# A change to a kernel

A Trainium2 kernel in Tile for eight cores. Each change is traced through the code before it is run; then its result is given, and at the end why.

## The inputs

From the reference program:

~~~python
D_MODEL = 1024
BATCH = 1
SEQ = 512
DEPTH = 2
CHUNK = 64
N_A_LAYERS = DEPTH // 2
N_B_LAYERS = DEPTH - N_A_LAYERS
EPS = 1e-6
RET_HEADS = 4
RET_DK = D_MODEL // RET_HEADS
RET_DV = 2 * RET_DK
RET_QK = RET_HEADS * RET_DK
RET_V = RET_HEADS * RET_DV
RET_IN = 2 * RET_QK + 2 * RET_V
ROPE_BASE = 10000.0
DIFF_HEAD_DIM = 64
DIFF_HEADS = D_MODEL // (2 * DIFF_HEAD_DIM)
DIFF_QK = DIFF_HEADS * 2 * DIFF_HEAD_DIM
DIFF_V = DIFF_HEADS * 2 * DIFF_HEAD_DIM
Q_BLOCK = 128
N_GROUPS = 4
EXPERTS_PER_GROUP = 4
N_EXPERTS = N_GROUPS * EXPERTS_PER_GROUP
TOP_K_IN_GROUP = 2
EXPERT_HIDDEN = D_MODEL
ROUTE_BLOCK = 128
kernel_name = 'yoco_retention_diffattn_hmoe_adaln'
_drawn_inputs = setup_float32
def setup_float32(seed: int = 0) -> dict:
    key = jax.random.key(0)
    ks = jax.random.split(key, 32)
    f32 = jnp.float32
    D = D_MODEL
    def nrm(k, shape, fan_in):
        return jax.random.normal(k, shape, f32) * (fan_in ** -0.5)
    def gain(k, shape):
        return 1.0 + 0.02 * jax.random.normal(k, shape, f32)
    def small(k, shape):
        return 0.01 * jax.random.normal(k, shape, f32)
    return {
        'x': jax.random.normal(ks[0], (BATCH, SEQ, D), f32),
        'c': jax.random.normal(ks[1], (BATCH, D), f32),
        'ada_w': nrm(ks[2], (DEPTH, D, 6 * D), D),
        'ada_b': small(ks[3], (DEPTH, 6 * D)),
        'norm_mix': gain(ks[4], (DEPTH, D)),
        'norm_ffn': gain(ks[5], (DEPTH, D)),
        'ret_w_in': nrm(ks[6], (N_A_LAYERS, D, RET_IN), D),
        'ret_gn': gain(ks[7], (N_A_LAYERS, RET_V)),
        'ret_w_out': nrm(ks[8], (N_A_LAYERS, RET_V, D), RET_V),
        'kv_ada_w': nrm(ks[9], (D, 2 * D), D),
        'kv_ada_b': small(ks[10], (2 * D,)),
        'kv_norm': gain(ks[11], (D,)),
        'kv_w': nrm(ks[12], (D, DIFF_QK + DIFF_V), D),
        'k_norm': gain(ks[13], (DIFF_HEAD_DIM,)),
        'diff_w_q': nrm(ks[14], (N_B_LAYERS, D, DIFF_QK), D),
        'q_norm': gain(ks[15], (N_B_LAYERS, DIFF_HEAD_DIM)),
        'diff_lam': 0.1 * jax.random.normal(ks[16], (N_B_LAYERS, 4, DIFF_HEAD_DIM), f32),
        'diff_subln': gain(ks[17], (N_B_LAYERS, 2 * DIFF_HEAD_DIM)),
        'diff_w_out': nrm(ks[18], (N_B_LAYERS, DIFF_V, D), DIFF_V),
        'moe_w_group': nrm(ks[19], (DEPTH, D, N_GROUPS), D),
        'moe_b_group': small(ks[20], (DEPTH, N_GROUPS)),
        'moe_w_expert': nrm(ks[21], (DEPTH, D, N_EXPERTS), D),
        'moe_b_expert': small(ks[22], (DEPTH, N_EXPERTS)),
        'moe_w1': nrm(ks[23], (DEPTH, N_EXPERTS, D, EXPERT_HIDDEN), D),
        'moe_w3': nrm(ks[24], (DEPTH, N_EXPERTS, D, EXPERT_HIDDEN), D),
        'moe_w2': nrm(ks[25], (DEPTH, N_EXPERTS, EXPERT_HIDDEN, D), EXPERT_HIDDEN),
    }
def setup_float32(seed=0):
    import zlib
    import numpy as np
    out = dict(_drawn_inputs(seed))
    spreads = {}
    factors = {'kv_ada_b': 3.821,
     'kv_norm': 6.432,
     'k_norm': 6.265,
     'q_norm': 8.0,
     'diff_lam': 2.876,
     'diff_subln': 4.726,
     'moe_b_group': 3.62,
     'moe_b_expert': 3.964}
    for name, (base, spread) in spreads.items():
        noise = np.random.default_rng([zlib.crc32(name.encode()), seed]).standard_normal(out[name].shape)
        drawn = base * np.exp(spread * noise) if base else spread * noise
        out[name] = jnp.asarray(drawn.astype(out[name].dtype))
    for name, factor in factors.items():
        out[name] = (out[name] * factor).astype(out[name].dtype)
    return out
def setup_inputs():
    return {k: jnp.asarray(v).astype(jnp.bfloat16) for k, v in setup_float32(0).items()}
~~~

## The kernel

This version passes the check below. Parts that the changes do not touch are left out, as marked.

~~~python
import math
import numpy as np
from concourse import mybir
import concourse.bass as bass
from concourse.kernels.custom_comms import mesh
G = [list(range(8))]
F32 = mybir.dt.float32
F16 = mybir.dt.float16
BF = mybir.dt.bfloat16
ALU = mybir.AluOpType
ACT = mybir.ActivationFunctionType
AX = mybir.AxisListType
EPS = 1e-6
D = 1024
T = 512
LI = 0.8 - 0.6 * math.exp(-0.3)
# ... lines 17 to 31 left out
def kernel(tc, ins, outs):
# ... lines 33 to 38 left out
    blk = np.zeros((128, 128), np.float32)
# ... lines 40 to 51 left out
    pid = nc.sync.partition_id()
    head = (pid >> 1) & 3
    V, S, PE, GP, SY = nc.vector, nc.scalar, nc.tensor, nc.gpsimd, nc.sync
    from contextlib import ExitStack
    es = ExitStack()
    K = es.enter_context(tc.sbuf_pool(name="K", bufs=1))
# ... lines 58 to 62 left out
    SY.dma_start(out=crow[:], in_=ins["c"][0].rearrange("(k p) -> k p", p=128))
    id32 = K.tile([128, 128], F32, name="id32")
    S.dma_start(out=id32[:], in_=id_d[:, :])
    W = {}
    WN = ["w1a", "w3a", "w1b", "w3b", "w2a", "w2b"]
    def wtile(nm, l):
        W[nm] = K.tile([128, 8, D], BF, name=nm + l, tag=nm)
        return W[nm]
    vh = pid & 1
    def wload(nm, l):
        src = ins["moe_" + nm[:2]]
        t = W[nm][:].rearrange("p k f -> p (k f)").rearrange("p (g f) -> p g f", g=2)
        for gg in range(2):
            e = head + 4 * (gg + (2 if nm[2] == "b" else 0))
            for q in range(2):
                if nm[1] == "2":
                    SY.dma_start(out=t[:, gg, 2048 * q:2048 * q + 2048].rearrange("p (k f) -> p k f", k=2),
                                 in_=src[l, bass.ds(e, 1), bass.ds(vh * 512 + 256 * q, 256), :].rearrange("a (k p) f -> p (a k) f", p=128))
                else:
                    SY.dma_start(out=t[:, gg, 2048 * q:2048 * q + 2048].rearrange("p (k f) -> p k f", k=4),
                                 in_=src[l, bass.ds(e, 1), 512 * q:512 * q + 512, bass.ds(vh * 512, 512)].rearrange("a (k p) f -> p (a k) f", p=128))
# ... lines 84 to 89 left out
    E1f = E1[:].rearrange("p k f -> p (k f)")
    wq, wk, wv, wg = (E1f[:, i * 2048:(i + 1) * 2048].rearrange("p (k f) -> p k f", k=8) for i in range(4))
    wB1 = wtile("w3b", "e")
    ada_w, ada_b = ins["ada_w"], ins["ada_b"]
    awv = [ada_w[l].rearrange("(k p) f -> p k f", p=128) for l in range(2)]
    kvav = ins["kv_ada_w"].rearrange("(k p) f -> p k f", p=128)
    SY.dma_start(out=wA, in_=awv[0][:, :, bass.ds(pid * 256, 256)])
    bA = K.tile([2, 128], BF, name="bA")
    SY.dma_start(out=bA[:], in_=ada_b[0:1, bass.ds(pid * 256, 256)].rearrange("a (j p) -> (a j) p", p=128))
    xs = K.tile([128, 4, D], BF, name="xs", tag="hk")
    for c in range(4):
        SY.dma_start(out=xs[:, c, :], in_=ins["x"][0, c * 128:(c + 1) * 128, :])
# ... lines 102 to 107 stand in the diff
    cos, sin, dec = E3[:, 4, :], E3[:, 5, :], E3[:, 6, :]
    id16 = K.tile([128, 128], F16, name="id16")
    V.tensor_copy(id16[:], id32[:])
    one1 = K.tile([1, 128], F32, name="one1")
    V.memset(one1[:], 1.0)
    mh = K.tile([128, 1], F32, name="mh")
    V.memset(mh[:], -0.5)
    epsc = K.tile([128, 1], F32, name="epsc")
    V.memset(epsc[:], EPS)
# ... lines 117 to 120 left out
    SAB = K.tile([128, 240], F16, name="SAB")
    V.memset(SAB[:], 0.0)
    def warm(n, out, rhs):
        for _ in range(n):
            PE.matmul(out, wz[:], rhs, start=True, stop=True)
    onesb = K.tile([128, 128], BF, name="onesb")
    V.memset(onesb[:], 1.0)
    def rsq(t, n):
        V.tensor_scalar(t, t, 1.0 / n, EPS, ALU.mult, ALU.add)
        GP.tensor_tensor(t, t, mh[0:t.shape[0], :].to_broadcast(list(t.shape)), ALU.pow)
    xcur = K.tile([128, T], F32, name="xcur")
    I16 = mybir.dt.int16
    pouti = K.tile([128, 4, 1026], I16, name="pout")
    pout = pouti[:].bitcast(F16)
    def a2a(dst, src):
        mesh.tile_mesh_alltoall_device(tc, dst, src, "R (S p) c f -> S (R p) c f", sizes=dict(c=4, p=16), replica_groups=G)
    def a2a_y(dst, src):
        mesh.tile_mesh_alltoall_device(tc, dst, src, "R (S p) c f -> S (c p) R f", sizes=dict(c=4, p=16), replica_groups=G)
    def ag(dst, src):
        mesh.tile_mesh_allgather_device(tc, dst, src, "R (h p) f -> S (R p) h f", sizes=dict(h=8, p=16), replica_groups=G)
    def ag_w(dst, src):
        mesh.tile_mesh_allgather_device(tc, dst, src, "R (c p) f -> S (R p) c f", sizes=dict(c=4, p=16), replica_groups=G)
    def own_rstd(nm, x, junk, pf):
        ss = K.tile([128, 1], F32, name=nm)
        S.activation(junk, x, ACT.Square, accum_out=ss[:])
        PE.matmul(pf, fold32, ss[:], start=True, stop=True)
        V.tensor_scalar(ss[:], pf, EPS, None, ALU.add)
# ... lines 148 to 176 stand in the diff
        S.copy(hT32[:].rearrange("p k t -> p (k t)"), pt)
        V.scalar_tensor_tensor(hw, xa, ss[:], rows[("sh2", l)][:], ALU.mult, ALU.add)
        hall = K.tile([128, 8, T], F16, name="hall%d" % l, tag="x16")
        ag(hall[:], hw)
        wr32, br32 = RC[l]
        pl = pw_[0:64, 0:20]
        for k in range(8):
            PE.matmul(pl, hT32[:, k % 4, 64 * (k // 4):64 * (k // 4) + 64], wr32[:, k, :], start=(k == 0), stop=(k == 7))
        lg = K.tile([64, 20], F32, name="lg%d" % l)
# ... lines 186 to 191 stand in the diff
    hT = K.tile([128, 8, T], F16, name="hT", tag="hT")
    colA = K.tile([128, 16], F32, name="colA")
    nmT = K.tile([128, 8], F32, name="nmT")
    a1 = K.tile([128, 8], F32, name="a1")
    ada0 = DR.tile([8, 4, 128], F32, name="ada0")
    ada1 = DR.tile([8, 8, 128], F32, name="ada1")
    def ada(AP, wt, bt, nb, tg):
# ... lines 199 to 203 left out
        V.tensor_reduce(ac[:], pa[:], AX.X, ALU.add)
        pr = AP.tile([nb, 128], F32, name="pr", tag=tg)
        PE.transpose(pr[:], ac[:], id32[:])
        rw = (K if nb == 8 else R).tile([nb, 128], F32, name="rw%d" % nb)
        V.tensor_tensor(rw[:], pr[:], bt[:], ALU.add)
        return rw
    with tc.psum_pool(name="AP", bufs=1) as AP:
        ca = R.tile([8, 128], F32, name="ca")
# ... lines 212 to 217 left out
        gA = R.tile([16, 128], F32, name="gA")
        mesh.tile_mesh_allgather_device(tc, gA[:], rA[:], "R j f -> S (R j) f", replica_groups=G)
        nm32 = R.tile([8, 128], F32, name="nm32")
        V.tensor_copy(nm32[:], nmr[:])
        pn = AP.tile([128, 8], F32, name="pn", tag="pc")
        PE.transpose(pn[:], nm32[:], id32[0:8, 0:8])
        V.tensor_copy(nmT[:], pn[:])
        ss = K.tile([128, 4], F32, name="ss")
        for c in range(4):
            jk = R.tile([128, D], F32, name="jk", tag=("sT", "o2")[c % 2])
            if c % 2:
# ... lines 229 to 240 stand in the diff
        pts = []
        for k in range(8):
            if k % 2 == 0:
                pt2 = AP.tile([128, 2, T], F16, name="pt%d" % k)
            for c in range(4):
                PE.transpose(pt2[:, k % 2, c * 128:(c + 1) * 128], x16[:, c, k * 128:(k + 1) * 128], id16[:])
            pts.append(pt2[:, k % 2, :])
        pg = AP.tile([128, 16], F32, name="pg", tag="pc")
        PE.transpose(pg[:], gA[:], id32[0:16, 0:16])
        V.tensor_copy(colA[:], pg[:])
# ... lines 251 to 257 stand in the diff
        pwm = AP.tile([128, T], F32, name="pwm", tag="pa")
        warm(5, pwm[:], hT[:, 0, :])
    rows = {}
    def load_row(l, n, dep=None):
        i = ["g1", "sh2", "sc2", "g2"].index(n)
        if (n, l) in (("g1", 0), ("g2", 0), ("g2", 1)):
            t = K.tile([128, D], F32, name="%s_%d" % (n, l), tag="g")
# ... lines 265 to 288 left out
                                 in_=ada1[r, j:j + n_, :].rearrange("j f -> (j f)").partition_broadcast(64))
                    b += n_
        rows[(n, l)] = t
        if n == "sc2":
            nf = K.tile([128, T], BF, name="nf%d" % l, tag="nf")
            for h in range(2):
# ... lines 295 to 303 stand in the diff
    GP.tensor_copy(wv[0:16, 0, 0:4], gA[:, 0:4])
    GP.tensor_copy(wg[0:16, 0, 0:4], gA[:, 0:4])
    SY.dma_start(out=cos, in_=cos_d[:, :])
    SY.dma_start(out=sin, in_=sin_d[:, :])
    SY.dma_start(out=wv, in_=win[:, :, bass.ds(pid * 256 + 2048, 256)])
    SY.dma_start(out=wB0, in_=awv[0][:, :, bass.ds(pid * 512 + 2048, 512)])
    bB0 = K.tile([4, 128], BF, name="bB0")
    SY.dma_start(out=bB0[:], in_=ada_b[0:1, bass.ds(pid * 512 + 2048, 512)].rearrange("a (j p) -> (a j) p", p=128))
    SY.dma_start(out=wg, in_=win[:, :, bass.ds(pid * 256 + 4096, 256)])
    gnr = K.tile([2, 128], BF, name="gnr")
    SY.dma_start(out=gnr[:], in_=ins["ret_gn"][0:1, bass.ds(pid * 256, 256)].rearrange("a (j p) -> (a j) p", p=128))
    SY.dma_start(out=dec, in_=dec_d[bass.ds(head, 1), :, :].rearrange("a p f -> (a p) f"))
    SY.dma_start(out=wo, in_=ins["ret_w_out"][0, bass.ds(pid * 256, 256), :].rearrange("(j p) f -> p j f", p=128))
    bB1 = K.tile([8, 128], BF, name="bB1")
# ... lines 318 to 328 stand in the diff
            SY.dma_start(out=xo16[64 * h + 16 * c:64 * h + 16 * c + 16, :],
                         in_=ins["x"][0, bass.ds(pid * 16 + c * 128, 16), 512 * h:512 * h + 512])
# ... lines 331 to 336 stand in the diff
            SY.dma_start(out=wr[:, l, :, 4:20], in_=ins["moe_w_expert"][l].rearrange("(k p) f -> p k f", p=128))
# ... lines 338 to 350 stand in the diff
    router_consts()
# ... lines 352 to 362 stand in the diff
        pgn = RP.tile([128, 2], F32, name="pgn", tag="ss")
        PE.transpose(pgn[:], gn32[:], id32[0:2, 0:2])
        gnT = K.tile([128, 2], F32, name="gnT")
        V.tensor_copy(gnT[:], pgn[:])
        qk = {}
        for nm, w in (("q", wq), ("k", wk)):
            ps = []
            for j in range(2):
                p = RP.tile([128, T], F32, name="p%d" % j, tag="p%d" % j)
                for k in range(8):
                    PE.matmul(p[:], w[:, k, j * 128:(j + 1) * 128], hT[:, k, :], start=(k == 0), stop=(k == 7))
                ps.append(p)
            r = R.tile([128, 2, T], F16, name=nm + "r")
            t1, t2, t3, t4 = (E3[:, i, :] for i in range(4))
            V.tensor_tensor(t1, ps[0][:], cos, ALU.mult)
            V.tensor_tensor(t2, ps[1][:], sin, ALU.mult)
            GP.tensor_tensor(r[:, 0, :], t1, t2, ALU.subtract)
            V.tensor_tensor(t3, ps[1][:], cos, ALU.mult)
            V.tensor_tensor(t4, ps[0][:], sin, ALU.mult)
            GP.tensor_tensor(r[:, 1, :], t3, t4, ALU.add)
            qk[nm] = r
        rB0 = ada(RP, wB0, bB0, 4, "ss")
        mesh.tile_mesh_allgather_device(tc, ada0[:], rB0[:], "R j f -> S R j f", replica_groups=G)
        late_early_loads()
        v16 = R.tile([128, 4, 256], F16, name="v16")
        for c in range(4):
            p = RP.tile([128, 256], F32, name="pv", tag="p%d" % (c % 2))
            for k in range(8):
                PE.matmul(p[:], hT[:, k, c * 128:(c + 1) * 128], wv[:, k, :], start=(k == 0), stop=(k == 7))
# ... lines 392 to 402 left out
        sT = R.tile([128, 4, T], F16, name="sT")
        for m in range(4):
            n = T - 128 * m
            p = RP.tile([128, T], F32, name="psc", tag="p2")
            for j in range(2):
                PE.matmul(p[:, 0:n], qk["k"][:, j, m * 128:(m + 1) * 128], qk["q"][:, j, m * 128:T], start=(j == 0), stop=(j == 1))
            V.tensor_tensor(sT[:, m, 0:n], p[:, 0:n], dec[:, 0:n], ALU.mult)
        yT = R.tile([128, 2, T], F16, name="yT", tag="kr")
        o2 = R.tile([128, 2, T], BF, name="o2")
        for j in range(2):
            p = RP.tile([128, T], F32, name="po", tag="p%d" % j)
            for m in range(4):
                PE.matmul(p[:, m * 128:T], v16[:, m, j * 128:(j + 1) * 128], sT[:, m, 0:T - 128 * m], start=(m == 0), stop=(m == 3))
            S.activation(o2[:, j, :], p[:], ACT.Square)
            V.scalar_tensor_tensor(yT[:, j, :], p[:], gnT[:, j:j + 1], gs[:, j, :], ALU.mult, ALU.mult)
        pss = RP.tile([128, 4], F32, name="pss", tag="ss")
# ... lines 419 to 421 left out
        V.tensor_copy(pouti[:, :, 1024:1026].bitcast(F32), pss[:].rearrange("p (c o) -> p c o", o=1))
        for c in range(4):
            for hf in range(2):
                p = RP.tile([128, T], F32, name="pw", tag="p%d" % hf)
                for j in range(2):
                    PE.matmul(p[:], yT[:, j, c * 128:(c + 1) * 128], wog[:, j, hf * 512:(hf + 1) * 512], start=(j == 0), stop=(j == 1))
                if hf == 0:
# ... lines 429 to 455 stand in the diff
        dg = K.tile([128, 4, 240], F16, name="dg")
        GP.memset(dg[:], 0.0)
        for h in range(4):
            V.tensor_scalar(dg[:, h, 112:128], SAB[:, 112:128], s4[:, h:h + 1], None, ALU.mult)
        for hf in range(2):
            for h in range(4):
                PE.matmul(pz[:], dg[:, h, 112 - 64 * hf - 16 * h:240 - 64 * hf - 16 * h], rb[:, h, hf * 512:(hf + 1) * 512], start=False, stop=(hf == 1 and h == 3))
        pf = RP.tile([128, 1], F32, name="pfm", tag="ss")
        pt_ = RP.tile([128, T], F32, name="ptm", tag="p1")
        pl_ = RP.tile([128, 20], F32, name="plm", tag="ss")
        hall0, lg0 = ffn_in(0, pz[:], pf[:], pt_[:], pl_, None, True)
# ... lines 467 to 469 left out
    def after_w0(dep):
        for nm in ("w1b", "w3b", "w2a", "w2b"):
            gate(wtile(nm, "0"), dep)
            wload(nm, 0)
    def mid0(dep):
# ... lines 475 to 477 left out
        mesh.tile_mesh_allgather_device(tc, ada1[:], rc[:], "R j f -> S R j f", replica_groups=G)
        env["L1"] = l1_prep(nc, ins, K, SY, V, S, PE, GP, ada1, id32, pid, blk, dep)
# ... lines 480 to 483 left out
    def after_w1(dep):
        for nm in ("w2a", "w2b"):
            gate(wtile(nm, "1"), dep)
            wload(nm, 1)
    env = dict(locals())
    moe(env, 0)
    wq, wk, wv, mc, qn32, _, mk, on, sub, nlam, l1_post = env["L1"]
    with tc.sbuf_pool(name="T1", bufs=1) as R, tc.psum_pool(name="QP", bufs=2) as RP:
# ... lines 492 to 498 stand in the diff
            if nm == "w2b":
                wo = wtile(nm, "o")
                gate(wo, x16[:, 0, 0:4])
                for q in range(4):
                    SY.dma_start(out=wo[:, 2 * q:2 * q + 2, :], in_=ins["diff_w_out"][0, 256 * q:256 * q + 256, :].rearrange("(k p) f -> p k f", p=128))
                continue
            t = wtile(nm, "1")
            gate(t, x16[:, 0, 0:4])
            wload(nm, 1)
        hT = K.tile([128, 8, T], F16, name="hT1", tag="hT")
        hk = K.tile([128, 8, T], F16, name="hk", tag="hk")
        for k in range(8):
            pt = RP.tile([128, T], F16, name="pt1", tag="p%d" % (k % 2))
            for c in range(4):
                PE.transpose(pt[:, c * 128:(c + 1) * 128], x16[:, (k // 4) * 4 + c, (k % 4) * 128:(k % 4 + 1) * 128], id16[:])
            if k in (1, 5):
                V.tensor_scalar(hk[:, k, :], pt[:], mc[:, 2, k:k + 1], mc[:, 3, k:k + 1], ALU.mult, ALU.add)
# ... lines 516 to 541 stand in the diff
            for k in range(8):
# ... lines 543 to 568 stand in the diff
            aT = R.tile([128, T], F16, name="aT", tag="aT", bufs=2)
            S.copy(aT[:, 0:n], pt[:, 0:n])
            po = RP.tile([128, 128], F32, name="po1", tag="p1")
            for j in range(i + 1):
# ... lines 573 to 594 stand in the diff
        for r in range(8):
            PE.transpose(pt[:, r, :], yb[:, r, :], id16[0:64, 0:64])
        V.tensor_copy(yT[:, :, 64:128], pt[:])
        p = RP.tile([128, T], F32, name="pz1", tag="p1")
# ... lines 599 to 605 stand in the diff
        pt_ = RP.tile([128, T], F32, name="ptm1", tag="p0")
        pl_ = RP.tile([128, 20], F32, name="plm1", tag="p2")
        env["hall1"], env["lg1"] = ffn_in(1, xcur[:], pf[:], pt_[:], pl_, None, False)
        load_row(1, "g2")
    moe(env, 1)
    ob = env["ob"]
    og = K.tile([128, 8, T], BF, name="og", tag="x16")
    ag(og[:], ob[:])
    for h in range(2):
        (SY, S)[h].dma_start(out=outs[0][0, :, h * T:(h + 1) * T].rearrange("(c q) d -> q c d", q=128), in_=og[:, 4 * h:4 * h + 4, :])
    es.close()
def l1_prep(nc, ins, K, SY, V, S, PE, GP, ada1, id32, pid, blk, dep):
    wq = K.tile([128, 8, 128], BF, name="wq1")
    wk = K.tile([128, 8, 128], BF, name="wk1")
    wv = K.tile([128, 8, 128], BF, name="wv1")
    adT = K.tile([32, 128], F32, name="adT")
    nr = K.tile([16, 128], BF, name="nr")
    GP.tensor_copy(nr[:, 0:4], dep[0:16, :])
    SY.dma_start(out=nr[0:8, :], in_=ins["norm_mix"][1].rearrange("(k p) -> k p", p=128))
    SY.dma_start(out=nr[8:16, :], in_=ins["kv_norm"].rearrange("(k p) -> k p", p=128))
    qn = K.tile([128, 2], BF, name="qn")
    GP.tensor_copy(qn[:], dep[:, 0:2])
    for hf in range(2):
        SY.dma_start(out=qn[hf * 64:(hf + 1) * 64, 0:1], in_=ins["q_norm"][0].rearrange("(p o) -> p o", o=1))
        SY.dma_start(out=qn[hf * 64:(hf + 1) * 64, 1:2], in_=ins["k_norm"].rearrange("(p o) -> p o", o=1))
    lamt = K.tile([128, 4, 64], BF, name="lamt")
    GP.tensor_copy(lamt[:, 0, 0:4], dep)
    SY.dma_start(out=lamt[:], in_=ins["diff_lam"][0].partition_broadcast(128))
    sub = K.tile([128, 128], BF, name="sub")
    SY.dma_start(out=sub[:], in_=ins["diff_subln"][0].partition_broadcast(128))
    kvw = ins["kv_w"].rearrange("(k p) f -> p k f", p=128)
    mk = K.tile([1, 128], BF, name="mk")
    GP.memset(mk[:], 0.0)
    GP.memset(mk[:, 0:64], -1e30)
    on = K.tile([1, T], BF, name="on")
    GP.memset(on[:], 0.0)
    GP.memset(on[:, T - 64:T], 1.0)
    if True:
        SY.dma_start(out=adT[0:4, :], in_=ada1[1, 2:6, :])
        SY.dma_start(out=adT[4:8, :], in_=ada1[2, 0:4, :])
        SY.dma_start(out=adT[8:14, :], in_=ada1[0, 0:6, :])
        SY.dma_start(out=adT[14:16, :], in_=ada1[1, 0:2, :])
# ... lines 648 to 650 left out
        SY.dma_start(out=wq[:], in_=ins["diff_w_q"][0].rearrange("(k p) f -> p k f", p=128)[:, :, bass.ds(pid * 128, 128)])
        SY.dma_start(out=wk[:], in_=kvw[:, :, bass.ds(pid * 128, 128)])
        SY.dma_start(out=wv[:], in_=kvw[:, :, bass.ds(pid * 128 + 1024, 128)])
    def post(RP, dep):
        pad = RP.tile([128, 32], F32, name="pad", tag="p0")
# ... lines 656 to 659 left out
        GP.tensor_copy(qn32[:], dep[:, 0:2])
        GP.tensor_copy(lp[:, 0, 0:4], dep)
        V.tensor_copy(nr32[:], nr[:])
        p = RP.tile([128, 16], F32, name="pnr", tag="p1")
# ... lines 664 to 666 left out
        for i in range(2):
            V.scalar_tensor_tensor(mc[:, 2 * i, :], pad[:, 16 * i:16 * i + 8], 1.0, nrc[:, 8 * i:8 * i + 8], ALU.add, ALU.mult)
            V.tensor_copy(mc[:, 2 * i + 1, :], pad[:, 16 * i + 8:16 * i + 16])
        V.tensor_scalar(qn32[:, 0:1], qn[:, 0:1], 0.125, None, ALU.mult)
        V.tensor_copy(qn32[:, 1:2], qn[:, 1:2])
        V.tensor_tensor(lp[:], lamt[:, 0:4:2, :], lamt[:, 1:4:2, :], ALU.mult)
        ls = K.tile([128, 2], F32, name="ls")
        V.tensor_reduce(ls[:], lp[:], AX.X, ALU.add)
# ... lines 675 to 684 stand in the diff
    trib, iot, iop, sel = RC["c"]
    I32 = mybir.dt.int32
    ET = mybir.EngineType
    with tc.sbuf_pool(name="M%d" % l, bufs=1) as M, tc.psum_pool(name="MP%d" % l, bufs=1) as MP:
# ... lines 689 to 694 stand in the diff
        gs = M.tile([64, 1], F32, name="gs")
        S.activation(ge[:], lg[:, 0:4], ACT.Exp, bias=gm[:], accum_out=gs[:])
        mk = M.tile([64, 4], F32, name="mk")
        V.tensor_scalar(mk[:], lg[:, 0:4], gm[:], 0.0, ALU.add, ALU.is_ge)
        V.tensor_scalar(mk[:], mk[:], -1.0, 1e30, ALU.add, ALU.mult)
        em = M.tile([64, 16], F32, name="em")
        V.tensor_tensor(em[:].rearrange("p (g e) -> p g e", e=4), lg[:, 4:20].rearrange("p (g e) -> p g e", e=4),
                        mk[:].unsqueeze(2).to_broadcast([64, 4, 4]), ALU.add)
# ... lines 703 to 706 left out
        S.activation(w12[:, 1:2], w12[:, 1:2], ACT.Exp)
        dn = M.tile([64, 1], F32, name="dn")
        V.tensor_scalar(dn[:], w12[:, 1:2], 1.0, gs[:], ALU.add, ALU.mult)
        V.reciprocal(w12[:, 0:1], dn[:])
        V.tensor_tensor(w12[:, 1:2], w12[:, 1:2], w12[:, 0:1], ALU.mult)
        W1 = M.tile([64, 16], F32, name="W1")
        V.tensor_scalar(W1[:], em[:], m8[:, 1:2], w12[:, 1:2], ALU.is_equal, ALU.mult)
        W0 = M.tile([64, 16], F32, name="W0")
        V.tensor_scalar(W0[:], em[:], m8[:, 0:1], w12[:, 0:1], ALU.is_equal, ALU.mult)
        wt = M.tile([64, 16], F16, name="wt")
        V.tensor_tensor(wt[:], W0[:], W1[:], ALU.add)
# ... lines 718 to 728 stand in the diff
        V.tensor_reduce(w4[:], ws[:], AX.X, ALU.add)
        mb = M.tile([128, 4, 4], BF, name="mb")
        V.tensor_scalar(mb[:], w4[:], 0.0, None, ALU.is_gt)
        pos = pm[0][:, 0:16].rearrange("p (c e) -> p c e", e=4)
        cnt = pm[1][:, 0:4]
# ... lines 734 to 737 left out
        PE.matmul(pos, trib[:], mb[:], start=True, stop=False)
        for c in range(3):
            PE.matmul(pos[:, c + 1:4, :], onesb[:], mb[:, c:c + 1, :].to_broadcast([128, 3 - c, 4]), start=False, stop=(c == 2))
        s1 = M.tile([128, 4, 2], F32, name="s1")
        s1b = M.tile([128, 4, 2], F32, name="s1b")
        V.scalar_tensor_tensor(s1[:], pos[:, :, 1:4:2], 1.0, mb[:, :, 1:4:2], ALU.add, ALU.mult)
        V.scalar_tensor_tensor(s1b[:], pos[:, :, 0:4:2], -512.0, mb[:, :, 0:4:2], ALU.add, ALU.mult)
        V.tensor_tensor(s1[:], s1[:], s1b[:], ALU.subtract)
# ... lines 746 to 752 stand in the diff
        Bb = M.tile([128, 4], F32, name="Bb")
        GP.tensor_tensor(nA[:], c4[:, 0:1], c4[:, 1:2], ALU.add)
        GP.tensor_copy(Bb[:, 0:1], c4[:, 0:1])
        GP.tensor_tensor(Bb[:, 2:3], nA[:], c4[:, 2:3], ALU.add)
        GP.tensor_scalar(Bb[:, 1:4:2], Bb[:, 0:4:2], 1.0, None, ALU.add)
        GP.tensor_scalar(ci[:, 4:6], c4[0:1, 0:4:2], -1.0, 512.0, ALU.mult, ALU.add)
        GP.tensor_copy(ci[:, 6:7], nA[0:1, :])
        cs = M.tile([128, 4, 4], F32, name="cs")
        bcB = Bb[:].unsqueeze(1).to_broadcast([128, 4, 4])
        V.tensor_tensor(cs[:, :, 0:4:2], bcB[:, :, 0:4:2], pos[:, :, 0:4:2], ALU.subtract)
        V.tensor_tensor(cs[:, :, 1:4:2], bcB[:, :, 1:4:2], pos[:, :, 1:4:2], ALU.add)
        V.tensor_tensor(cs[:], cs[:], mb[:], ALU.mult)
        s16 = M.tile([128, 2, 4], F16, name="s16")
        with nc.allow_low_precision(reason="one nonzero term; exact in fp16"):
            V.tensor_reduce(s16[:, 0, :], cs[:], AX.X, ALU.add)
            V.tensor_reduce(s16[:, 1, :], w4[:], AX.X, ALU.add)
# ... lines 769 to 773 left out
        def widths(i):
            rgs = vload(ET.PE, i, i + 2, 1)
            for j in (i, i + 1):
                sr = PE.shape_register(j)
                PE.move_shape([sr], [[(1 if j % 2 else -1, rgs[j - i])]])
                srs.append(sr)
        def wv(nm, g):
            t = W[nm + "ab"[g // 2]][:].rearrange("p k f -> p (k f)").rearrange("p (g f) -> p g f", g=2)[:, g % 2, :]
            return t.rearrange("p (k f) -> p k f", f=D if nm == "w2" else 512)
        for i in (0, 2):
            (full,) = vload(ET.Pool, i, i + 1, 1)
            with tc.If(full > 511):
                for n in ("w1", "w3", "w2"):
                    GP.tensor_copy(wv(n, i + 1), wv(n, i))
        def side(ap, g):
            return (ap[..., 0:512] if g % 2 else ap[..., 511::-1]).shape_from_register(srs[g])
        yE = K.tile([128, 2, 8 * T], F16, name="yE%d" % l, tag="rbx")
        yT = yE[:, 0, :].rearrange("p (k t) -> p k t", k=4)
        ysl = yE[:, 1, :].rearrange("p (h s d) -> p h s d", h=2, s=4)
        xA = K.tile([128, 8, T], BF, name="xT%d" % l, tag="hk")
        xB = env["pouti"][:].rearrange("p c f -> p (c f)")[:, 0:4096].bitcast(BF).rearrange("p (k t) -> p k t", k=8)
        xT = [xA[:], xB]
        xlo = [yE[:, i, :].bitcast(BF).rearrange("p (k t) -> p k t", k=8) for i in range(2)]
        for sp in range(2):
            widths(2 * sp)
            for k2 in range(4):
                p2 = sbp[(4 * sp + k2) % 3]
                for kk in range(2):
                    k = 2 * k2 + kk
                    p = p2[:, kk * T:kk * T + T]
                    for g in (2 * sp, 2 * sp + 1):
                        for c in range(4):
                            PE.matmul(side(p, g), hall[:, (k // 4) * 4 + c, (k % 4) * 128:(k % 4 + 1) * 128], side(P[:, c, sp, :], g), start=(c == 0), stop=(c == 3))
                dst = xT[sp][:, 2 * k2:2 * k2 + 2, :]
                src = p2[:].rearrange("p (k t) -> p k t", k=2)
                if k2 % 2 or l == 0:
                    S.copy(dst, src)
                else:
                    V.tensor_copy(dst, src)
# ... lines 813 to 825 stand in the diff
                p2 = sbp[(2 + st) % 3]
                pa, pb = p2[:, 0:T], p2[:, T:2 * T]
                for wn, p in (("w1", pa), ("w3", pb)):
                    for g in (2 * sp, 2 * sp + 1):
                        w = wv(wn, g)
                        xs = [xT[sp], xlo[sp]] if l == 0 else [xT[sp]]
                        for k in range(8):
# ... lines 833 to 838 stand in the diff
                if sp == 1:
                    V.scalar_tensor_tensor(PT[:, m, :], pm[0][:], iop[:, m:m + 1], wbc[:], ALU.is_equal, ALU.mult)
        offs = {}
        for nm, E in (("V", ET.DVE), ("S", ET.Activation)):
            offs[nm] = vload(E, 4, 7, 0)
        def down(hf):
            for m in range(4):
                for sp in range(2):
                    p = sbp[(2 * m + sp + 1) % 2]
                    for g in (2 * sp, 2 * sp + 1):
                        w = wv("w2", g)
                        mm = 4 * hf + m
                        o = p[:, 512:1024] if g % 2 else p[:, 511::-1]
                        for k in range(4):
                            PE.matmul(o.shape_from_register(srs[g]), w[:, k, mm * 128:(mm + 1) * 128], side(hid[:, k, sp, :], g), start=(k == 0), stop=(k == 3))
                    of = offs["VS"[m % 2]]
                    dst = yT[:, m, bass.ds(of[2], 512)] if sp else yT[:, m, 0:512]
                    src = p[:, bass.ds(of[sp], 512)]
                    if m % 2:
                        S.copy(dst, src)
                    else:
                        V.tensor_copy(dst, src)
        def tr(hf):
            for st in range(4):
                p = pm[st // 2][:].bitcast(F16).rearrange("p (s f) -> p s f", s=2)
                for m in range(4):
                    PE.transpose(p[:, st % 2, m * 128:(m + 1) * 128], yT[:, m, st * 128:(st + 1) * 128], id16[:])
                if st == 1:
# ... lines 867 to 869 left out
        def comb(hf):
            for c2 in range(2):
                p2 = sbp[2 if hf == 0 else 2 - c2]
# ... lines 873 to 890 left out
        SAB = env["SAB"]
        PE.matmul(p, id32[:], xcur[:], start=True, stop=False)
        for hf, rr in ((0, r0), (1, r1)):
            for q in range(4):
                PE.matmul(p, SAB[:, 112 - 64 * hf - 16 * q:240 - 64 * hf - 16 * q], rr[:, q, :], start=False, stop=(hf == 1 and q == 3))
        if l == 0:
            jk = M.tile([128, T], F32, name="jk1", tag="sa", bufs=2)
            ss = env["own_rstd"]("ss1", p, jk[:], pm[1][:, 0:1])
            xn = M.tile([128, T], F16, name="xn1")
            V.tensor_scalar(xn[:], p, ss[:], None, ALU.mult)
            env["x16b"] = K.tile([128, 8, T], F16, name="x16b", tag="x16")
# ... lines 902 to 909 left out
~~~

## The check

Each version is built for the chip and then run in the instruction-level simulator with its race detector on. The run must end, and the outputs must be finite and agree with the reference within bounds. A version can fail by a data race, a semaphore race, a deadlock, NaN or inf, wrong values, a read of memory that it has not written, or a refusal by the build. The simulator fills memory that was never written with NaN and refuses most reads of bytes that still belong to an earlier tile. Tile gives a tile its slot at its first write; tiles of one tag take their slots in the order in which the code first writes them, while other ready work may be reordered; a deadlock over slots is found when the kernel is built.

## Change 1, to the kernel above

~~~diff
--- before.py
+++ after.py
@@ -102,6 +102,7 @@
     nmr = K.tile([8, 128], BF, name="nmr")
     S.dma_start(out=nmr[:], in_=ins["norm_mix"][0].rearrange("(k p) -> k p", p=128))
     win = ins["ret_w_in"][0].rearrange("(k p) f -> p k f", p=128)
+    SY.dma_start(out=wq, in_=win[:, :, bass.ds(head * 256, 256)])
     T0cm = tc.sbuf_pool(name="T0", bufs=1)
     R = T0cm.__enter__()
     E3 = K.tile([128, 8, T], F32, name="E3", tag="rbx")
@@ -148,29 +149,30 @@
         GP.tensor_tensor(ss[:], ss[:], mh[:], ALU.pow)
         return ss
     CB = {}
+    env_ = {}
     def router_bias(l, pt, pl, st):
         wr32, br32 = RC[l]
         sh = rows[("sh2", l)]
         for k in range(4):
             PE.transpose(pt[:, k * 128:(k + 1) * 128], sh[:, k * 128:(k + 1) * 128], id32[:])
-        V.tensor_copy(st, pt)
+        S.copy(st, pt)
         for k in range(8):
             o = 128 * (k % 4) + 64 * (k // 4)
             PE.matmul(pl, st[:, o:o + 64], wr32[:, k, :], start=(k == 0), stop=False)
         PE.matmul(pl, one1[:, 0:64], br32, start=False, stop=True)
         CB[l] = K.tile([64, 20], F32, name="cb%d" % l)
-        V.tensor_copy(CB[l][:], pl)
+        S.copy(CB[l][:], pl)
     def ffn_in(l, x, pf, pt, pw_, rhs, copy):
         HB = K.tile([128, 3, T], F16, name="HB%d" % l, tag="hT")
         xa = HB[:, 0:2, :].rearrange("p a f -> p (a f)").bitcast(F32)
         hw = HB[:, 2, :]
         ss = K.tile([128, 1], F32, name="ssm%d" % l)
         jk = K.tile([128, T], F32, name="jkm%d" % l, tag="ac8")
+        S.activation(jk[:], x, ACT.Square, accum_out=ss[:])
         V.tensor_tensor(xa, x, rows[("sc2", l)][:], ALU.mult)
-        S.activation(jk[:], x, ACT.Square, accum_out=ss[:])
+        PE.matmul(pf, fold32, ss[:], start=True, stop=True)
         for k in range(4):
             PE.transpose(pt[:, k * 128:(k + 1) * 128], xa[:, k * 128:(k + 1) * 128], id32[:])
-        PE.matmul(pf, fold32, ss[:], start=True, stop=True)
         V.tensor_scalar(ss[:], pf, EPS, None, ALU.add)
         GP.tensor_tensor(ss[:], ss[:], mh[:], ALU.pow)
         hT32 = K.tile([128, 4, 128], F32, name="hT32%d" % l, tag="sh2x")
@@ -186,6 +188,7 @@
         V.scalar_tensor_tensor(lg[:], pl, ss[0:64, :], CB[l][:], ALU.mult, ALU.add)
         if copy:
             S.copy(xcur[:], x)
+        env_["hw%d" % l] = hw
         return hall, lg
     cT = K.tile([128, 8, 2], F16, name="cT")
     x16 = K.tile([128, 4, D], F16, name="x16", tag="x16")
@@ -229,12 +232,16 @@
                 S.activation(jk[:], xs[:, c, :], ACT.Square, accum_out=ss[:, c:c + 1])
             else:
                 V.tensor_tensor_reduce(jk[:], xs[:, c, :], xs[:, c, :], 1.0, 0.0, ALU.mult, ALU.add, ss[:, c:c + 1])
-        rsq(ss[:], D)
+        rsq(ss[:, 0:3], D)
+        rsq(ss[:, 3:4], D)
         pw0 = AP.tile([128, T], F32, name="pw0", tag="pa")
         for _ in range(8):
             PE.matmul(pw0[:], wz[:].bitcast(BF), xs[:, 3, 0:512], start=True, stop=True)
         for c in range(4):
-            if c == 1:
+            if c == 3:
+                S.activation(x16[:, c, 0:512], xs[:, c, 0:512], ACT.Copy, scale=ss[:, c:c + 1])
+                V.tensor_scalar(x16[:, c, 512:1024], xs[:, c, 512:1024], ss[:, c:c + 1], None, ALU.mult)
+            elif c == 5:
                 S.activation(x16[:, c, :], xs[:, c, :], ACT.Copy, scale=ss[:, c:c + 1])
             else:
                 V.tensor_scalar(x16[:, c, :], xs[:, c, :], ss[:, c:c + 1], None, ALU.mult)
@@ -251,7 +258,7 @@
         V.tensor_scalar(a1[:], colA[:, 8:16], 1.0, None, ALU.add)
         V.tensor_tensor(a1[:], a1[:], nmT[:], ALU.mult)
         for k in range(8):
-            if k % 2:
+            if k in (1, 4, 7):
                 S.activation(hT[:, k, :], pts[k], ACT.Identity, scale=a1[:, k:k + 1], bias=colA[:, k:k + 1])
             else:
                 V.tensor_scalar(hT[:, k, :], pts[k], a1[:, k:k + 1], colA[:, k:k + 1], ALU.mult, ALU.add)
@@ -295,9 +302,7 @@
                 SY.dma_start(out=nf[64 * h:64 * h + 64, :], in_=ins["norm_ffn"][l, 512 * h:512 * h + 512].partition_broadcast(64))
             GP.tensor_tensor(t[:], t[:], nf[:], ALU.mult)
             GP.tensor_tensor(t[:], t[:], nf[:], ALU.add)
-    for i_ in range(2):
-        GP.tensor_copy(E1f[0:16, 2048 * i_:2048 * i_ + 4], gA[:, 0:4])
-    SY.dma_start(out=wq, in_=win[:, :, bass.ds(head * 256, 256)])
+    GP.tensor_copy(wk[0:16, 0, 0:4], gA[:, 0:4])
     SY.dma_start(out=wk, in_=win[:, :, bass.ds(head * 256 + 1024, 256)])
     GP.tensor_copy(E3[0:16, 4, 0:4], gA[:, 0:4])
     GP.tensor_copy(E3[0:16, 5, 0:4], gA[:, 0:4])
@@ -318,11 +323,11 @@
     SY.dma_start(out=bB1[0:6, :], in_=ada_b[1:2, bass.ds(pid * 768, 768)].rearrange("a (j p) -> (a j) p", p=128))
     SY.dma_start(out=bB1[6:8, :], in_=ins["kv_ada_b"][bass.ds(pid * 256, 256)].rearrange("(j p) -> j p", p=128))
     ct = K.tile([128, 780], F32, name="ct")
+    GP.tensor_copy(ct[0:16, 0:4], gA[:, 0:4])
     SY.dma_start(out=ct[:], in_=c_d[:, :])
     fold32, foldr, blk, tri = (ct[:, 128 * i:128 * i + 128] for i in range(4))
     iop = ct[:, 512:516]
     iot = ct[:, 516:772].bitcast(F16)
-    V.tensor_copy(SAB[:, 112:128], ct[:, 772:780].bitcast(F16))
     xo16 = R.tile([128, T], BF, name="xo16")
     for h in range(2):
         for c in range(4):
@@ -331,6 +336,8 @@
     RC = {}
     def router_consts():
         wr = K.tile([128, 2, 8, 20], BF, name="wr")
+        GP.tensor_copy(wr[0:16, 0, 0, 0:4], gA[:, 0:4])
+        GP.tensor_copy(wr[0:16, 1, 0, 0:4], gA[:, 0:4])
         br = K.tile([1, 2, 20], BF, name="br")
         for l in range(2):
             SY.dma_start(out=wr[:, l, :, 0:4], in_=ins["moe_w_group"][l].rearrange("(k p) f -> p k f", p=128))
@@ -338,13 +345,16 @@
         SY.dma_start(out=br[:, :, 0:4], in_=ins["moe_b_group"][:, :].unsqueeze(0))
         SY.dma_start(out=br[:, :, 4:20], in_=ins["moe_b_expert"][:, :].unsqueeze(0))
         wr32 = K.tile([128, 2, 8, 20], F32, name="wr32")
-        GP.tensor_copy(wr32[:], wr[:])
         br32 = K.tile([1, 2, 20], F32, name="br32")
-        GP.tensor_copy(br32[:], br[:])
         for l in range(2):
             RC[l] = (wr32[:, l, :, :], br32[:, l, :])
         trib = K.tile([128, 128], BF, name="trib")
-        GP.tensor_copy(trib[:], tri)
+        def casts():
+            GP.tensor_copy(wr32[:], wr[:])
+            GP.tensor_copy(br32[:], br[:])
+            GP.tensor_copy(trib[:], tri)
+            V.tensor_copy(SAB[:, 112:128], ct[:, 772:780].bitcast(F16))
+        RC["casts"] = casts
         sel = K.tile([128, 4], F16, name="sel")
         SY.dma_start(out=sel[:], in_=sel_d[bass.ds(pid, 1), :, :].rearrange("a p f -> (a p) f"))
         RC["c"] = (trib, iot, iop, sel)
@@ -352,11 +362,11 @@
     def late_early_loads():
         for n in ("g1", "sh2", "sc2"):
             load_row(0, n)
+        SY.dma_start(out=wB1[:, :, 0:768], in_=awv[1][:, :, bass.ds(pid * 768, 768)])
+        SY.dma_start(out=wB1[:, :, 768:1024], in_=kvav[:, :, bass.ds(pid * 256, 256)])
         wtile("w1a", "0")
         gate(W["w1a"], gA[:, 0:4])
         wload("w1a", 0)
-        SY.dma_start(out=wB1[:, :, 0:768], in_=awv[1][:, :, bass.ds(pid * 768, 768)])
-        SY.dma_start(out=wB1[:, :, 768:1024], in_=kvav[:, :, bass.ds(pid * 256, 256)])
     with tc.psum_pool(name="RP", bufs=2) as RP:
         gn32 = R.tile([2, 128], F32, name="gn32")
         V.tensor_copy(gn32[:], gnr[:])
@@ -429,27 +439,29 @@
                     V.tensor_copy(pout[:, c, 0:512], p[:])
                 else:
                     S.copy(pout[:, c, 512:1024], p[:])
+        RC["casts"]()
+        V.tensor_copy(xcur[:], xo16[:])
+        rbi = K.tile([128, 4, 1026], I16, name="rb", tag="rbx")
+        rb = rbi[:].bitcast(F16)
+        a2a(rbi[:], pouti[:])
         rB1 = ada(RP, wB1, bB1, 8, "ss")
-        V.tensor_copy(xcur[:], xo16[:])
         pt_ = RP.tile([128, T], F32, name="ptb", tag="p2")
         pl_ = RP.tile([64, 20], F32, name="plb", tag="ss")
         st_ = R.tile([128, T], F32, name="stb", tag="sT")
         router_bias(0, pt_[:], pl_[:], st_[:])
-        rbi = K.tile([128, 4, 1026], I16, name="rb", tag="rbx")
-        rb = rbi[:].bitcast(F16)
-        a2a(rbi[:], pouti[:])
         for nm in ("w3a",):
             gate(wtile(nm, "0"), rb[:, 0, 0:4])
             wload(nm, 0)
         load_row(0, "g2", rb[:, 0, 0:4])
         pwm = RP.tile([128, T], F32, name="pwm", tag="p2")
-        warm(13, pwm[:], pout[:, 3, 512:1024])
         pz = RP.tile([128, T], F32, name="pz", tag="p0")
         PE.matmul(pz[:], id32[:], xcur[:], start=True, stop=False)
+        warm(5, pwm[:], pout[:, 3, 512:1024])
         sq = K.tile([128, 4], F32, name="sq")
         V.tensor_copy(sq[:].rearrange("p (r o) -> p r o", o=1), rbi[:, :, 1024:1026].bitcast(F32))
         pf = RP.tile([128, 4], F32, name="pf", tag="ss")
         PE.matmul(pf[:], foldr, sq[:], start=True, stop=True)
+        warm(4, pwm[:], rb[:, 3, 0:512])
         s4 = K.tile([128, 4], F32, name="s4")
         V.tensor_scalar(s4[:], pf[:], 1.0 / 512, EPS, ALU.mult, ALU.add)
         GP.tensor_tensor(s4[:], s4[:], mh[:].to_broadcast([128, 4]), ALU.pow)
@@ -492,7 +504,7 @@
         x16, xn = env["x16b"], env["xn"]
         l1_post(RP, xn[:, 0:4])
         pwm = RP.tile([128, T], F32, name="pwm", tag="p3")
-        warm(9, pwm[:], xn[:])
+        warm(7, pwm[:], xn[:])
         for n in ("g1", "sh2", "sc2"):
             load_row(1, n)
         for nm in ("w1a", "w3a", "w2b", "w1b"):
@@ -516,26 +528,27 @@
             else:
                 S.activation(hk[:, k, :], pt[:], ACT.Identity, scale=mc[:, 2, k:k + 1], bias=mc[:, 3, k:k + 1])
             V.tensor_scalar(hT[:, k, :], pt[:], mc[:, 0, k:k + 1], mc[:, 1, k:k + 1], ALU.mult, ALU.add)
+        blkb = K.tile([128, 128], BF, name="blkb")
+        GP.tensor_copy(blkb[:], blk)
         qkT = {}
         pqs, p2s = [], []
-        rq = R.tile([128, 2, T], F32, name="rq")
+        dmy = R.tile([1, 1], F32, name="dmy")
+        S.activation(dmy[:], epsc[0:1, :], ACT.Sqrt)
         for i, (w, h) in enumerate(((wq, hT), (wk, hk))):
             p = RP.tile([128, T], F32, name="pq", tag="p0")
             for k in range(8):
                 PE.matmul(p[:], w[:, k, :], h[:, k, :], start=(k == 0), stop=(k == 7))
-            q2 = R.tile([128, T], F32, name="q2", tag="q2", bufs=2)
+            q2 = R.tile([128, T], BF, name="q2")
             S.activation(q2[:], p[:], ACT.Square)
             p2 = RP.tile([128, T], F32, name="pq2", tag="p1")
-            PE.matmul(p2[:], blk, q2[:], start=True, stop=True)
-            pqs.append(p)
-            p2s.append(p2)
-        for i in range(2):
-            S.activation(rq[:, i, :], p2s[i][:], ACT.Ln, scale=1.0 / 64, bias=epsc[:])
-        S.activation(rq[:], rq[:], ACT.Exp, scale=-0.5)
-        for i, nm in enumerate("qk"):
-            o = R.tile([128, T], F16, name=nm + "T")
-            V.scalar_tensor_tensor(o[:], pqs[i][:], qn32[:, i:i + 1], rq[:, i, :], ALU.mult, ALU.mult)
-            qkT[nm] = o
+            PE.matmul(p2[:], blkb[:], q2[:], start=True, stop=True)
+            rq = R.tile([128, T], F32, name="rq%d" % i)
+            S.activation(rq[:], p2[:], ACT.Sqrt, scale=1.0 / 64, bias=epsc[:])
+            o = R.tile([128, T], F16, name="qk"[i] + "T")
+            V.reciprocal(rq[:], rq[:])
+            V.scalar_tensor_tensor(o[:], p[:], qn32[:, i:i + 1], rq[:], ALU.mult, ALU.mult)
+            qkT["qk"[i]] = o
+        S.activation(dmy[:], epsc[0:1, :], ACT.Exp)
         v16 = R.tile([128, 4, 128], F16, name="v1")
         for c in range(4):
             p = RP.tile([128, 128], F32, name="pv1", tag="p%d" % (2 + c % 2))
@@ -543,26 +556,30 @@
                 PE.matmul(p[:], hk[:, k, c * 128:(c + 1) * 128], wv[:, k, :], start=(k == 0), stop=(k == 7))
             S.copy(v16[:, c, :], p[:])
         y16 = R.tile([128, 4, 128], F16, name="y16")
-        for i in range(4):
+        es_, sms = {}, {}
+        for i in (3, 2, 1, 0):
             n = 128 * (i + 1)
-            es_, iv = [], []
+            sm = R.tile([128, 2], F32, name="sm%d" % i)
             for t in range(2):
                 p = RP.tile([128, T], F32, name="psx", tag="p%d" % (2 + t))
                 pl = slice(64 * t, 64 * t + 64)
                 PE.matmul(p[:, 0:n], qkT["q"][pl, i * 128:(i + 1) * 128], qkT["k"][pl, 0:n], start=True, stop=False)
-                PE.matmul(p[:, 0:n], mk[:], on[:, T - n:T], start=False, stop=True)
+                PE.matmul(p[:, n - 64:n], mk[:], on[:, T - 64:T], start=False, stop=True)
                 mx = R.tile([128, 1], F32, name="mx", tag="mx", bufs=4)
                 V.tensor_reduce(mx[:], p[:, 0:n], AX.X, ALU.max, negate=True)
-                e = R.tile([128, T], F16, name="e", tag="e", bufs=4)
-                sm = R.tile([128, 1], F32, name="sm", tag="sm", bufs=4)
-                S.activation(e[:, 0:n], p[:, 0:n], ACT.Exp, bias=mx[:], accum_out=sm[:])
-                V.reciprocal(sm[:], sm[:])
-                es_.append(e)
-                iv.append(sm)
-            V.tensor_tensor(iv[1][:], iv[1][:], nlam[:], ALU.mult)
-            V.tensor_scalar(es_[1][:, 0:n], es_[1][:, 0:n], iv[1][:], None, ALU.mult)
+                e = R.tile([128, n], F16, name="e%d%d" % (i, t))
+                S.activation(e[:], p[:, 0:n], ACT.Exp, bias=mx[:], accum_out=sm[:, t:t + 1])
+                es_[i, t] = e
+            sms[i] = sm
+        for i in (3, 2, 1, 0):
+            n = 128 * (i + 1)
+            sm = sms[i]
+            iv = R.tile([128, 2], F32, name="iv", tag="iv", bufs=2)
+            V.reciprocal(iv[:], sm[:])
+            rr = R.tile([128, 1], F32, name="rr", tag="rr", bufs=2)
+            V.scalar_tensor_tensor(rr[:], sm[:, 0:1], iv[:, 1:2], nlam[:], ALU.mult, ALU.mult)
             a = R.tile([128, T], F16, name="a", tag="a", bufs=2)
-            V.scalar_tensor_tensor(a[:, 0:n], es_[0][:, 0:n], iv[0][:], es_[1][:, 0:n], ALU.mult, ALU.add)
+            V.scalar_tensor_tensor(a[:, 0:n], es_[i, 1][:], rr[:], es_[i, 0][:], ALU.mult, ALU.add)
             pt = RP.tile([128, T], F16, name="pta", tag="p0")
             for j in range(i + 1):
                 PE.transpose(pt[:, j * 128:(j + 1) * 128], a[:, j * 128:(j + 1) * 128], id16[:])
@@ -573,22 +590,17 @@
                 PE.matmul(po[:], aT[:, j * 128:(j + 1) * 128], v16[:, j, :], start=(j == 0), stop=(j == i))
             so = R.tile([128, 1], F32, name="so", tag="so", bufs=2)
             jo = R.tile([128, 128], F32, name="jo", tag="jo", bufs=2)
-            S.activation(jo[:], po[:], ACT.Square, accum_out=so[:])
+            S.activation(jo[:], po[:], ACT.Square, scale=iv[:, 0:1], accum_out=so[:])
             V.tensor_scalar(so[:], so[:], 1.0 / 128, EPS, ALU.mult, ALU.add)
             GP.tensor_tensor(so[:], so[:], mh[:], ALU.pow)
-            V.tensor_scalar(so[:], so[:], 1.0 - LI, None, ALU.mult)
+            V.tensor_tensor(so[:], so[:], iv[:, 0:1], ALU.mult)
             V.scalar_tensor_tensor(y16[:, i, :], po[:], so[:], sub[:], ALU.mult, ALU.mult)
         yb = K.tile([64, 8, 128], F16, name="yb", tag="rbx")
         a2a_y(yb[:], y16[:])
         gate(wtile("w3b", "1"), yb[:, 0, 0:4])
         wload("w3b", 1)
         pwm = RP.tile([128, T], F32, name="pwm", tag="p3")
-        pt_ = RP.tile([128, T], F32, name="ptb1", tag="p0")
-        pl_ = RP.tile([64, 20], F32, name="plb1", tag="p2")
-        st_ = R.tile([128, T], F32, name="stb1", tag="q2", bufs=2)
-        router_bias(1, pt_[:], pl_[:], st_[:])
-        warm(2, pwm[:], aT[:])
-        warm(3, pwm[:], y16[:].rearrange("p c f -> p (c f)"))
+        warm(8, pwm[:], aT[:])
         yT = R.tile([128, 8, 192], F16, name="yT1")
         GP.memset(yT[:], 0.0)
         pt = RP.tile([128, 8, 64], F16, name="pty", tag="p0")
@@ -599,7 +611,11 @@
         for hf in range(2):
             for r in range(8):
                 PE.matmul(p[:], yT[:, r, 64 - 64 * hf:192 - 64 * hf], wo[:, r, hf * 512:(hf + 1) * 512], start=(hf == 0 and r == 0), stop=(hf == 1 and r == 7))
-        t1 = R.tile([128, T], F32, name="tz1", tag="q2", bufs=2)
+        pt_ = RP.tile([128, T], F32, name="ptb1", tag="p0")
+        pl_ = RP.tile([64, 20], F32, name="plb1", tag="p2")
+        st_ = R.tile([128, T], F32, name="stb1", tag="rq0")
+        router_bias(1, pt_[:], pl_[:], st_[:])
+        t1 = R.tile([128, T], F32, name="tz1", tag="rq1")
         V.tensor_tensor(t1[:], p[:], rows[("g1", 1)][:], ALU.mult)
         V.tensor_tensor(xcur[:], xcur[:], t1[:], ALU.add)
         pf = RP.tile([128, 1], F32, name="pfm1", tag="p2")
@@ -675,10 +691,12 @@
         S.activation(ls[:], ls[:], ACT.Exp)
         V.tensor_tensor(nlam[:], ls[:, 1:2], ls[:, 0:1], ALU.subtract)
         V.tensor_scalar(nlam[:], nlam[:], -LI, None, ALU.add)
+        GP.tensor_scalar(subs[:], sub[:], 1.0 - LI, None, ALU.mult)
     mc = K.tile([128, 4, 8], F32, name="mc")
     qn32 = K.tile([128, 2], F32, name="qn32")
+    subs = K.tile([128, 128], F32, name="subs")
     nlam = K.tile([128, 1], F32, name="nlam")
-    return wq, wk, wv, mc, qn32, blk, mk, on, sub, nlam, post
+    return wq, wk, wv, mc, qn32, blk, mk, on, subs, nlam, post
 def moe(env, l):
     (tc, nc, ins, K, W, rows, RC, xcur, id32, id16, onesb, one1, rsq, ag, a2a, pout, V, S, PE, GP, SY) = (
         env[n] for n in "tc nc ins K W rows RC xcur id32 id16 onesb one1 rsq ag a2a pout V S PE GP SY".split())
@@ -689,6 +707,12 @@
         pm = [MP.tile([128, T], F32, name="pm%d" % i) for i in range(2)]
         hall, lg = env["hall%d" % l], env["lg%d" % l]
         env["after_h%d" % l](hall[:, 0, 0:4])
+        sbp = [MP.tile([128, 2 * T], F32, name="sb%d" % i) for i in range(3)]
+        hw = env["env_"]["hw%d" % l]
+        for i in range(6):
+            env["warm"](2 if i < 3 else 1, sbp[i % 3][:, 0:T], hw)
+            if i < 3:
+                env["warm"](1, sbp[i][:, T:2 * T], hw)
         gm = M.tile([64, 1], F32, name="gm")
         V.tensor_reduce(gm[:], lg[:, 0:4], AX.X, ALU.max, negate=True)
         ge = M.tile([64, 4], F32, name="ge")
@@ -718,11 +742,6 @@
         wall = M.tile([128, 4, 16], F16, name="wall")
         env["ag_w"](wall[:], wt[:])
         env["after_w%d" % l](wall[:, 0, 0:4])
-        sbp = [MP.tile([128, 2 * T], F32, name="sb%d" % i) for i in range(3)]
-        for i in range(5):
-            env["warm"](2 if i < 3 else 1, sbp[i % 3][:, 0:T], hall[:, 0, 0:T])
-            if i < 3:
-                env["warm"](1, sbp[i][:, T:2 * T], hall[:, 0, 0:T])
         ws = M.tile([128, 4, 4, 4], F16, name="ws")
         V.tensor_tensor(ws[:], wall[:].rearrange("p c (g e) -> p c g e", e=4), sel[:].unsqueeze(1).unsqueeze(1).to_broadcast([128, 4, 4, 4]), ALU.mult)
         w4 = M.tile([128, 4, 4], F32, name="w4")
@@ -746,7 +765,7 @@
         P = M.tile([128, 4, 2, T], BF, name="P", tag="P")
         for sp in range(2):
             for c in range(4):
-                V.tensor_scalar(P[:, c, sp, :], iot, s1[:, c, sp:sp + 1], None, ALU.is_equal)
+                (GP if sp and c > 1 else V).tensor_scalar(P[:, c, sp, :], iot, s1[:, c, sp:sp + 1], None, ALU.is_equal)
         c4 = M.tile([128, 4], F32, name="c4")
         V.tensor_copy(c4[:], cnt)
         nA = M.tile([128, 1], F32, name="nA")
@@ -813,13 +832,10 @@
                 if l == 0:
                     V.tensor_tensor(xlo[sp][:, 2 * k2:2 * k2 + 2, :], src, dst, ALU.subtract)
         env["mid%d" % l](xA[:, 7, 0:4])
-        for i in range(2):
-            for c in range(4):
-                PE.matmul(pm[i][:, c * 128:(c + 1) * 128], s16[:, i, c:c + 1].to_broadcast([128, 128]), id16[:], start=True, stop=True)
+        env["mid%d" % l](xA[:, 7, 0:4])
         hid = K.tile([128, 4, 2, T], BF, name="hid%d" % l, tag="hT")
         PT = M.tile([128, 4, T], F16, name="PT")
         wbc = M.tile([128, T], F32, name="wbc", tag="hw")
-        S.copy(wbc[:], pm[1][:])
         for sp in range(2):
             for m in range(4):
                 st = sp * 4 + m
@@ -833,6 +849,11 @@
                             for xi, xx in enumerate(xs):
                                 PE.matmul(side(p, g), w[:, k, m * 128:(m + 1) * 128], side(xx[:, k, :], g),
                                           start=(k == 0 and xi == 0), stop=(k == 7 and xi == len(xs) - 1))
+                if st == 3:
+                    for i in range(2):
+                        for c in range(4):
+                            PE.matmul(pm[i][:, c * 128:(c + 1) * 128], s16[:, i, c:c + 1].to_broadcast([128, 128]), id16[:], start=True, stop=True)
+                    S.copy(wbc[:], pm[1][:])
                 sa = M.tile([128, T], F32, name="sa", tag="sa", bufs=2)
                 S.activation(sa[:], pa, ACT.Silu)
                 V.tensor_tensor(hid[:, m, sp, :], sa[:], pb, ALU.mult)
~~~

### Trace

1. Hunks in order.
   - `wq` load moves ahead of `gA`, without its gate.
   - `env_` is added; `router_bias` evacuates on ScalarE; `ffn_in` reorders Square, `pf` matmul and transposes, and records `hw`.
   - `rsq` splits into columns 0:3 and 3:4; the `x16` and `hT` engine choices change.
   - `ct` and `wr` get gates; `wr32`, `br32`, `trib` and `SAB` fills move into `casts`.
   - The `wB1` loads move before `w1a`.
   - Layer 0's a2a moves ahead of `ada` and `router_bias`; the warms move.
   - Layer 1: `blkb`, bf16 `q2`, Sqrt plus reciprocal, `rq0`/`rq1`, `dmy`.
   - Attention: loops run 3,2,1,0, with `e%d%d`, `sm%d`, `iv`, `rr` tiles and a narrower mask matmul.
   - `warm(8, pwm[:], aT[:])` replaces two warms; `router_bias(1)` moves after the pz1 matmuls; `subs` is new.
   - moe: `sbp` and its warms move up and read `hw`; two or more of the P compares go to GpSimd; `mid` gets a second call; the pm broadcast matmuls and `wbc` copy move to `st == 3`.

2. Early `wq`. Does it overwrite something live? `wq` is `E1f[:, 0:2048]`; `wk`, `wv`, `wg` take the rest of the 8192 columns. Where `wA` lives is in lines left out, so that aliasing cannot be settled here. Tile orders accesses in any case, and `wk` keeps its gate.

3. `casts`. Who fills the moved tiles before their first read? `RC["casts"]()` is traced before `router_bias(0, ...)`, which reads `wr32` and `br32`; `SAB` is first read at `dg[:, h, 112:128]`, later still; `trib` is read in moe. The GpSimd operands `wr`, `br`, `tri` are SBUF. All three writers precede their readers.

4. `ffn_in`. `pf` is written before `pt`; these are separate PSUM tiles. `ss` comes from the Square, which is now first, and `S.copy` in `router_bias` reads PSUM on ScalarE, which the Trainium skill's PSUM page permits. `hw` is `HB[:, 2, :]`, with tag "hT". Its new reader is the warm at the head of moe, and the next "hT" tile, `hid`, is first written much later, so the slot is still HB's.

5. `rsq(ss[:, 0:3], D)`: the broadcast is `[128, 3]`, matching. For `c == 3` the two halves together cover 0:1024 of `x16`; the `c == 5` branch never runs. `hT` is filled for all eight k on one engine or the other.

6. Layer 0 order. `rbi` takes "rbx" from E3; E3's readers (`dec`, `cos`, `t1`) were all traced earlier. `ptb` then `pwm` share "p2" with two slots. `warm(4, pwm[:], rb[:, 3, 0:512])` reads columns the a2a filled. The `pz` group stays open while other banks are written, so its bits are untouched.

7. q/k norm. For i=0: `q2` is written, `p2` matmul, `rq0` = sqrt(mean + eps), reciprocal, then `qT`. For i=1 the single `q2` slot waits only for the matmul of i=0, which depends on nothing later. `blk` here is the `ct` slice, already loaded. The values match the former exp(-0.5 ln) form within bf16 rounding of the squares.

8. Attention algebra. With e0, e1 and sums s0, s1: `rr` = s0·nlam/s1, `a` = e1·rr + e0, which is s0 times the wanted map. Square uses scale `iv[:,0:1]` and `so` is multiplied by the same 1/s0, so the scaling cancels. The factor 1-LI moved to `subs`, written in `post`, called before the loop. The mask matmul now adds only to columns n-64:n, and `on[:, T-64:T]` is all ones there; elsewhere it formerly added zero. The eight `e%d%d` tiles have their own names, hence live together.

9. The reversed loop has a leftover: `aT` after it. Which tile does the warm read, and is it fully written? In the loop: `aT = R.tile([128, T], F16, name="aT", tag="aT", bufs=2)` and `S.copy(aT[:, 0:n], pt[:, 0:n])`.
   - First trip, i=3: n=512, slot 0, columns 0:512 written.
   - i=2: n=384, slot 1, columns 0:384.
   - i=1: n=256, slot 0 again, columns 0:256.
   - Last trip, i=0: n=128, slot 1 again, columns 0:128.

   After the loop the Python name `aT` is the i=0 tile. Is there any other writer of it in the printed lines? The PE readers take `aT[:, j * 128:(j + 1) * 128]` for j in range(1), and nothing else writes it.

10. The added line `warm(8, pwm[:], aT[:])` issues `PE.matmul(out, wz[:], rhs, ...)` with rhs all 512 columns. Columns 128:384 of that slot carry what the i=2 tile left there; columns 384:512 were written by neither of these two "aT" tiles. In the version before, the loop ended at i=3 with n=512, so the same full read found a fully written tile. Now 384 columns (768 bytes per partition) are read without a write by this tile. It does not matter that `pwm` is never read: the read itself is refused. It happens on every schedule.

11. Remaining places. `stb1` on "rq0" and `tz1` on "rq1" come after the `rq` readers. `plb1`, `pfm1`, `plm1` rotate through two "p2" slots, each read soon after. `ptb1` on "p0" follows `pty`, which is copied out into `yT`.

12. moe. `sbp` three times two banks plus `pm` two makes eight banks, as before. The GpSimd compares use SBUF `iot`, `s1` and `P`. At st=3 (sp=0, m=3) the pm matmuls and `wbc` copy precede the first reader, `PT[:, m, :]` at sp=1; `pos` and `cnt` were consumed earlier.

13. The second `env["mid%d" % l](...)`. Does it deadlock? For l=0 it repeats the allgather into `ada1` and `l1_prep`. The first call's weight tiles have only loads and gate copies in the printed lines, so their slots free before the second set needs them; `env["L1"]` keeps the second set. The repeat carries the same values. Part of mid0, and mid1, are left out, so nothing more is claimed; the printed lines show waste, not a cycle.

14. Weighing: step 10 is certain and needs no particular timing, while the repeated mid is only a possible trouble at build. The forecast is that the run is stopped at the warm matmul over `aT[:]` in layer 1, on bytes that the i=0 tile never wrote and that partly belong to the i=2 tile.

Verdict before the run: it reads memory that it has not written, or goes out of bounds (chance of passing: 4 in 100).

### Result

The version read memory that it had not written, or went out of bounds.

~~~text
concourse.bass_interp.WorkerFailure: Worker process crashed during simulation: 1 (exit code 1), 2 (exit code 1), 3 (exit code 1), 4 (exit code 1), 5 (exit code 1), 6 (exit code 1), 7 (exit code 1), 8 (exit code 1)
Worker 1 raised RuntimeError: Attempt to read data for sbuf tensor aT_2375 (id: 223) accessed memory that's potentially conflicting with
- sa_1739 (line 857, id: 151)
- aT_2333 (line 586, id: 211)
(The other workers' errors are in this exception's `raised`, and on stderr.)
~~~

## Trying a fix

Steps 9 and 10 found this fault: aT_2375 is the last-trip tile, aT_2333 (line 586) the i=2 tile in its slot, sa_1739 (line 857) the older SiLU tile beneath. A repair can use a wholly written 512-column rhs; y16 is one, filled by all four trips.

~~~diff
--- before.py
+++ after.py
@@ -601,5 +601,5 @@
         wload("w3b", 1)
         pwm = RP.tile([128, T], F32, name="pwm", tag="p3")
-        warm(8, pwm[:], aT[:])
+        warm(8, pwm[:], y16[:].rearrange("p c f -> p (c f)"))
         yT = R.tile([128, 8, 192], F16, name="yT1")
         GP.memset(yT[:], 0.0)
~~~

Each trip writes its own 128 columns of y16, so all 512 columns are written before the eight warm matmuls read them, and the tile has the same F16 dtype and width as aT. The a2a also only reads y16, so no write conflict arises. The remaining risk is a fault later in layer 1, above all from the doubled mid call, part of which stands in left-out lines; the run has already passed the build and layer 0. Chance of passing: 85 in 100.

The patched version passed the check.

The run confirms that a wholly written right-hand side ends the refused read, and that nothing later in either layer fails the check; the patched version was not run on a chip. The patch cures the fault and keeps all eight matmuls. It gives up some freedom of overlap: they now wait for the last write of `y16`. Reading `aT[:, 0:128]` into `pwm[:, 0:128]` would have kept the earlier point, untested.

## Why change 1 failed

The deciding rule, that the simulator refuses most reads of bytes that still belong to an earlier tile, this matmul's read among them, comes from the check and the message.

Only the checker objects: the printed code overwrites or discards `pwm`, and warm's matmuls use `start=True`, so stale values would reach no output. Not run on a chip.

The trace in hindsight. The forecast was right, and steps 9 and 10 decided it. The message confirms both kinds of stale owner, an earlier `aT` and another tile.

One count is loose. Step 3's "All three writers" counts only the GpSimd writes: `casts` has a fourth, VectorE's copy into `SAB`, which also precedes its reader.

Step 13's reading of the doubled `mid` call holds: the patched version keeps both calls and passes, so they cause neither a deadlock nor wrong values under the check. Steps 2 and 13 leaned on left-out lines and said so.

To carry over. When a loop's order is reversed and its tiles are filled to a width that depends on the index, check every use of the loop's tile name after the loop against the width written on the new last trip.
